# A change to a kernel

A Trainium2 kernel in raw Bass. Each change is traced through the code before it is run; then its result is given, and at the end why.

## The inputs

From the reference program:

~~~python
D_MODEL = 1024
BATCH = 1
SEQ = 256
DEPTH = 2
EPS = 1e-6
D_FF = 2816
CONV_WIDTH = 4
D_RG = D_MODEL // 2
RG_BLOCKS = 8
RG_C = 8.0
ML_HEADS = 4
D_ML = D_MODEL // 2
ML_HEAD_DIM = D_ML // ML_HEADS
ML_CHUNK = 128
D_AB_IN = 2 * D_RG + 4 * D_ML + 2 * ML_HEADS
NSA_HEADS = 16
NSA_GROUPS = 4
NSA_HEAD_DIM = 64
NSA_KV = NSA_GROUPS * NSA_HEAD_DIM
NSA_WIDTH = NSA_HEADS * NSA_HEAD_DIM
CMP_BLOCK = 32
CMP_STRIDE = 16
CMP_HIDDEN = 256
SEL_BLOCK = 64
SEL_TOPN = 8
WINDOW = 256
NSA_QBLOCK = 64
NSA_BRANCHES = 3
D_NSA_IN = NSA_WIDTH + 6 * NSA_KV + NSA_BRANCHES * NSA_HEADS
FORCED_SCORE = 1e6
N_EVEN = (DEPTH + 1) // 2
N_ODD = DEPTH // 2
DEPTH_2 = 1
CTX_LEN = 256
GRID_W = 64
POOL_WINDOWS = (2, 4, 8, 16)
POOL_WIDTH = D_MODEL // 2
POOL_GROUP = POOL_WIDTH // len(POOL_WINDOWS)
RET_HEADS = 4
RET_DK = 128
RET_DV = 256
RET_CHUNK = 128
ROPE_BASE = 10000.0
QK_WIDTH = RET_HEADS * RET_DK
V_WIDTH = RET_HEADS * RET_DV
OFF_POOL = 0
OFF_Q = OFF_POOL + POOL_WIDTH
def setup_inputs(seed=0):
    out = dict(first_inputs(seed))
    for name, value in second_inputs(seed + 1).items():
        if name != "x":
            out[name + "_2"] = value
    return out
def setup_inputs(seed=0):
    import zlib
    import numpy as np
    out = dict(_drawn_inputs(seed))
    spreads = {}
    factors = {'rg_b_r': 27.541,
     'rg_b_i': 8.0,
     'ml_conv_b': 5.144,
     'ml_b_i': 64.0,
     'nsa_pe_k': 8.0,
     'nsa_k_b1': 39.263,
     'nsa_v_b1': 7.943,
     'nsa_b_gate': 4.309,
     'norm_mix_g_2': 7.103,
     'norm_ffn_g_2': 36.376,
     'pool_scale_2': 3.134,
     'ret_norm_g_2': 24.036,
     'final_g_2': 7.757}
    for name, (base, spread) in spreads.items():
        noise = np.random.default_rng([zlib.crc32(name.encode()), seed]).standard_normal(out[name].shape)
        drawn = base * np.exp(spread * noise) if base else spread * noise
        out[name] = __import__('jax').numpy.asarray(drawn.astype(out[name].dtype))
    for name, factor in factors.items():
        out[name] = (out[name] * factor).astype(out[name].dtype)
    return out
~~~

## The kernel

This version passes the check below. Parts that the changes do not touch are left out, as marked.

~~~python
import concourse.bass as bass
from concourse import mybir
import numpy as np
from contextlib import ExitStack
F32 = mybir.dt.float32
F32R = mybir.dt.float32r
F16 = mybir.dt.float16
U32 = mybir.dt.uint32
ALU = mybir.AluOpType
ACT = mybir.ActivationFunctionType
AX = mybir.AxisListType
P = 128
# ... lines 13 to 54 left out
    def at(self, n):
        return self.sem, n + self.base
# ... lines 57 to 65 left out
        self.nc, self.tag, self.at, self.end = nc, tag, start, end
# ... lines 67 to 78 left out
class Modulation:
    def __init__(self, kernel):
        self.k = kernel
        self.at = kernel.ring_end + 80384
# ... lines 83 to 109 left out
        at = list(COLUMNS).index(part) + 1
# ... lines 111 to 127 left out
    def keep(self, act, at):
        kept, (self.moved,) = at("condw", 14, 32 * KD + 2), self.k.counters("mod_moved")
        act.wait_ge(*self.ready.at(2))
        for a, b in ((kept[:, 0:32 * KD], self.condw.rearrange("p k s -> p (k s)")), (kept[:, 32 * KD:], self.pick)):
            self.k.nc.scalar.activation(a, b, ACT.Copy).then_inc(self.moved.sem, 1)
        self.condw, self.pick = kept[:, 0:32 * KD].rearrange("p (k s) -> p k s", s=32), kept[:, 32 * KD:]
    def product(self, pe, bank, tile):
        for half in range(2):
            self.k.need(pe, tile + half)
            w = self.k.raw_slot(tile + half)
            for q in range(4):
                last = self.k.nc.tensor.matmul(bank[32 * q:32 * q + 32, :], self.condw[:, 4 * half + q, :], w[:, q * 512:(q + 1) * 512],
                                               start=half == 0, stop=half == 1)
            last.then_inc(self.k.released.sem, 1)
    def row(self, act, bank, row):
        self.k.nc.scalar.activation(row, bank[:, :], ACT.Copy).then_inc(self.copied.sem, 1)
    def turn(self, pe, i, bank, row):
        pe.wait_ge(*self.copied.at(i + 1))
        for c in range(4):
            last = self.k.nc.tensor.matmul(bank[:, 2 * c:2 * c + 2], row[:, c * P:(c + 1) * P], self.pick, start=True, stop=True)
        last.then_inc(self.turned.sem, 1)
    def take(self, act, i, j, bank):
        act.wait_ge(*self.turned.at(i + 1))
        self.k.nc.scalar.activation(self.k.modT[:, 4 * j:4 * j + 4, :], bank[:, 0:8].rearrange("p (c s) -> p c s", s=2), ACT.Copy
# ... lines 152 to 162 left out
        work.at = kernel.ring_end + 80 * 1024
# ... lines 164 to 239 left out
class Kernel:
    def __init__(self, nc, dram, out):
# ... lines 242 to 264 left out
        self.psum = [self.ctx.enter_context(nc.psum_tensor(f"bank{i}", [P, 512], F32)) for i in range(8)]
# ... lines 266 to 268 left out
        self.retired, self.blocks, self.update, self.closing = [], ExitStack(), None, None
# ... lines 270 to 275 left out
        (self.kept,) = self.counters("x_kept")
# ... lines 277 to 313 left out
        at = (n - N_TILES + 4) % RAW * TILE
        return self.raw[:, at:at + TILE]
    def parts(self, n):
        at = (self.highs(n) - (N_TILES - len(WHOLE)) + 1) % SPLIT * TILE
# ... lines 318 to 455 left out
    def keep_dve(self, dve, blocks):
        dve.wait_ge(*self.squared.at(1))
        for b in blocks:
            self.nc.vector.tensor_copy(self.x[:, 2 * b:2 * b + 2, :], self.banked(b)).then_inc(self.kept.sem, 1)
# ... lines 460 to 478 left out
    def sums_pe(self, pe, bank):
        pe.wait_ge(*self.reduced.at(1))
        self.nc.tensor.matmul(self.psum[bank][:, 0:T], self.ones, self.red, start=True, stop=True
                              ).then_inc(self.summed.sem, 1)
    def root_act(self, act, bank):
        act.wait_ge(*self.summed.at(1))
        self.nc.scalar.activation(self.R, self.psum[bank][:, 0:T], ACT.Sqrt, scale=1.0 / D, bias=self.eps
# ... lines 486 to 490 left out
    def columns_pe(self, pe, bank, turned):
        pe.wait_ge(*self.root.at(1))
        for t in range(TT):
            last = self.nc.tensor.transpose(self.psum[bank][:, t * P:(t + 1) * P], self.R[:, t * P:(t + 1) * P], self.ident)
        last.then_inc(turned.sem, 1)
    def columns_dve(self, dve, bank, turned, made):
        dve.wait_ge(*turned.at(1))
        self.nc.vector.tensor_copy(self.rcol.unsqueeze(2),
                                   self.psum[bank][:, 0:T].rearrange("p (t n) -> p t n", t=TT)[:, :, 0:1]
# ... lines 500 to 509 left out
    def end_update(self, spread=True):
        self.product_done.base += KD // 2 - (self.closing is not None)
        self.added.base += KD
        if spread:
            self.xhigh.base += KD
            self.xlow.base += KD
            self.kept.base += KD // 2
# ... lines 517 to 536 left out
        nc, ps = self.nc, self.psum
# ... lines 538 to 562 left out
        @self.block.tensor
        def _(pe):
            pe.wait_ge(*filled.at(3))
            for n in range(12):
                nc.tensor.matmul(ps[0][:, 0:P], self.ones, self.ones, start=True, stop=True)
            pe.wait_ge(*here.at(32))
            pe.wait_ge(*left.at(16))
            for b in range(KD // 2):
                if b == 2:
                    pe.wait_ge(*right.at(16))
                for k in (2 * b, 2 * b + 1):
                    for t in range(TT):
                        last = nc.tensor.transpose(ps[4 + b][:, (k % 2) * T + t * P:(k % 2) * T + (t + 1) * P],
                                                   x_in[:, t, k * P:(k + 1) * P], self.ident)
                last.then_inc(self.product_done.sem, 1)
            for n in range(4):
                nc.tensor.matmul(ps[0][:, 0:P], self.ones, self.ones, start=True, stop=True)
        self.update = ("copy", 4, None)
    def ffn(self, g0, gain, part, beside=None, skip=0, early=None):
        nc, ps = self.nc, self.psum
        v_, s_ = nc.vector, nc.scalar
        first = g0 == self.first
        gain = self.gains[:, gain, :]
        work = Arena(nc, f"ffn{g0}", self.ring_end + 4 * skip, self.keep)
        sq = work("sq", KD * T).rearrange("p (k t) -> p k t", k=KD)
        sg = work("silu", 2 * T).rearrange("p (c t) -> p c t", c=2)
        work.at += (192 - work.at + self.base) % 256
        hs = []
        for s in range(2):
            hs.append(tuple(work(f"h{s}{n}", 2 * T, dt=F32R).rearrange("p (c t) -> p c t", c=2) for n in ("high", "low")))
        h0 = tuple(Arena(nc, f"ffn{g0}first{n}", self.ring_end + 4 * skip + at, self.keep)("h", 2 * T, dt=F32R)
                   .rearrange("p (c t) -> p c t", c=2) for n, at in (("high", 0), ("low", 8 * T)))
        scaled, upped, silu, made, hhigh, hlow = self.counters("ffn_gate", "ffn_up", "ffn_silu", "ffn_h", "ffn_hhigh", "ffn_hlow")
        mod = self.modulation
        N = FFN_GROUPS
        i0 = FIRST_GROUP[part]
        each = len(COLUMNS[part]) // (N - 1 - i0)
        columns = lambda i: COLUMNS[part][each * (i - i0):each * (i - i0 + 1)] if i >= i0 else ()
        TURNS = (N - 3) // 2
        tile_a = lambda i: g0 + (3 * i - 1 if i else 0)
        tile_b = lambda i: tile_a(i) + 1
        tile_d = lambda i: g0 + 3 * i + 4 if i < N - 1 else g0 + 3 * N - 1
        bank = lambda i, up: ps[2 * (i % 2) + up]
        pair = lambda i, up: bank(i, up)[:, :].rearrange("p (c t) -> p c t", c=2)
        @self.block.sync
        def _(sp):
            if beside:
                beside.sync(sp)
            if first:
                self.loads(sp, g0, end=g0 + RAW)
                self.load_constants(sp)
            else:
                self.loads(sp, g0 + FFN_TILES, end=g0 + RAW + 1)
                sp.wait_ge(*self.added.at(KD))
            mod.load_rows(sp, part)
            if early:
                early(sp)
            for i in range(1, N - 1):
                self.loads(sp, g0 + FFN_TILES, end=max(g0 + 3 * i + 4, self.next_load))
                for n in columns(i):
                    mod.load_column(sp, n)
            self.loads(sp, g0 + FFN_TILES)
        @self.block.gpsimd
        def _(pool):
            if first:
                self.next_low = g0 + 3
                pool.wait_ge(self.low_done.sem, 3)
            self.make_lows(pool, g0 + FFN_TILES)
        @self.block.tensor
        def _(pe):
            def gate_up(i, second, loop):
                n = tile_b(i) if second else tile_a(i)
                fine = first and i == 0
                if not fine:
                    self.need_half(pe, n, 3 * loop)
                high, low = self.parts(n)
                for k in range(4):
                    if k == 2 and not fine:
                        self.need(pe, n, 3 * loop)
                    kk = k + 4 * second
# ... lines 643 to 648 stand in the diff
                        pe.wait_ge(*self.first_low.at(k + 1 + 3 * second))
                    elif fine:
                        self.need(pe, n)
                    for c in range(4):
                        at = slice(k * 512 + c * P, k * 512 + (c + 1) * P)
                        last = self.product(bank(i, c // 2)[:, (c % 2) * T:(c % 2 + 1) * T], (high[:, at], low[:, at]),
                                            [x[:, kk, :] for x in self.xT], kk == 0 and c % 2 == 0, kk == KD - 1 and c % 2 == 1)
                last.then_inc(self.released.sem, 1)
            def down(i, loop, start, stop):
                n = tile_d(i)
                self.need(pe, n, 3 * loop)
                high, low = self.parts(n)
                pe.wait_ge(*hlow.at(loop + (i + 1)))
                for j in range(KD):
                    for f in range(2):
                        at = slice(f * D + j * P, f * D + (j + 1) * P)
                        last = self.product(ps[4 + j // 2][:, (j % 2) * T:(j % 2 + 1) * T], (high[:, at], low[:, at]),
                                            [x[:, f, :] for x in (h0 if start else hs[i % 2])], start and f == 0 and j % 2 == 0,
                                            stop and f == 1 and j % 2 == 1)
                    if stop and j % 2 and j < KD - 1:
                        last.then_inc(self.product_done.sem, 1)
                last.then_inc(self.released.sem, 1)
            def group(i, loop=0):
                gate_up(i, 0, loop)
                gate_up(i, 1, loop)
                if i == 1:
                    pe.wait_ge(*self.kept.at(4))
                if i:
                    down(i - 1, loop, i == 1, False)
            gate_up(0, 0, 0)
            gate_up(0, 1, 0)
# ... lines 680 to 685 stand in the diff
                    self.settle_pace(bank(2, 0)[:, 0:P])
                for i in (2, 3):
                    group(i, turns * 2)
            group(N - 1)
            if beside:
                pe.wait_ge(*hlow.at(N))
                beside.tensor(pe)
            down(N - 1, 0, False, True)
        @self.block.scalar
        def _(act):
            if first:
                for b in range(2):
                    self.spread_act(act, gain, (2 * b, 2 * b + 1))
                    for k in (2 * b, 2 * b + 1):
                        act.wait_ge(*(self.first_in[k] if k < 3 else self.loaded[0]).at(16))
                        at = slice(k * 512, (k + 1) * 512)
                        s_.activation(self.parts(g0)[0][:, at], self.raw_slot(g0)[:, at], ACT.Copy
                                      ).then_inc((self.first_high if k < 3 else self.high_done).sem, 1)
                self.spread_act(act, gain, range(4, KD))
                for i in (1, 2):
                    act.wait_ge(*self.loaded[i].at(16))
                    for k in range(4):
                        at = slice(k * 512, (k + 1) * 512)
                        s_.activation(self.parts(g0 + i)[0][:, at], self.raw_slot(g0 + i)[:, at], ACT.Copy
                                      ).then_inc((self.first_high if k < 3 else self.high_done).sem, 1)
            else:
                self.spread_act(act, gain)
            if not first:
                self.make_high(act, g0 + 2)
            self.banked_squares_act(act, sq)
            def step(i, loop=0):
                h = h0 if i == 0 else hs[i % 2]
                self.make_high(act, self.ahead(tile_a(i)), loop)
                if i == 0:
                    if first:
                        self.make_high(act, self.ahead(tile_b(i)))
                    self.root_act(act, 4)
                    if not first:
                        self.make_high(act, self.ahead(tile_b(i)))
                act.wait_ge(*scaled.at(loop * 2 + (i + 1)))
                s_.activation(sg, pair(i, 0), ACT.Silu).then_inc(silu.sem, 1)
                if i:
                    self.make_high(act, self.ahead(tile_b(i)), loop)
                act.wait_ge(*made.at(loop * 2 + (i + 1)))
                s_.activation(h[0], pair(i, 1), ACT.Copy).then_inc(hhigh.sem, 1)
                if i:
                    self.make_high(act, self.ahead(tile_d(i - 1)), loop)
            step(0)
            step(1)
            if first:
                self.prepare_scalar(act)
            mod.make_rows(act, part)
            with act.Fori(0, TURNS) as turns:
                for i in (2, 3):
                    step(i, turns)
            if beside:
                beside.scalar_rows(act)
            step(N - 1)
            if beside:
                beside.scalar_columns(act)
        @self.block.vector
        def _(dve):
            if first:
                high, low = self.parts(g0)
                for b in range(2):
                    self.sum_dve(dve, b)
                    self.low_dve(dve, b, gain)
                    for k in (2 * b, 2 * b + 1):
                        at = slice(k * 512, (k + 1) * 512)
                        if k < 3:
                            dve.wait_ge(*self.first_high.at(k + 1))
                        else:
                            dve.wait_ge(self.high_done.sem, 1)
                        v_.tensor_tensor(low[:, at], self.raw_slot(g0)[:, at], high[:, at].bitcast(F32), ALU.subtract
                                         ).then_inc((self.first_low if k < 3 else self.low_done).sem, 1)
                for b in (2, 3):
                    self.sum_dve(dve, b)
                    self.low_dve(dve, b, gain)
                for i in (1, 2):
                    high, low = self.parts(g0 + i)
# ... lines 766 to 812 left out
        self.update, self.closing = ("half", 4, None), tile_d(N - 1)
# ... lines 814 to 922 left out
    def ab(self):
        nc, ps, G = self.nc, self.psum, G_AB
# ... lines 925 to 935 left out
        work.at = self.constants_end
# ... lines 937 to 952 left out
        def over(name, at, n, parts=P, dt=F32):
# ... lines 954 to 976 left out
        BANK = [0, 1, 2, 4, 3, 7, 0, 1, 2, 4, 0, 1, 2, 4, 0, 1, 2, 4, 0, 1]
        bank = lambda n: ps[BANK[n]]
        last_in = lambda n: max([m for m in range(n) if BANK[m] == BANK[n]], default=None)
        GB, HB = (7, 3, 5, 6), (5, 6, 7, 5)
        mnP, cumP, frP = ps[5][0:4, 0:T], ps[5][0:4, T:2 * T], ps[6][0:4, 0:T]
        rcP, dnP, ssP = (ps[7][:, 8 * i:8 * i + 8] for i in range(3))
        pair = lambda p: ps[GB[p]][:, :].rearrange("p (c t) -> p c t", c=2)
        uP = [ps[(2, 4)[c // 2]][:, (c % 2) * T:(c % 2 + 1) * T] for c in range(4)]
        tanh = [ps[b][:, :].rearrange("p (c t) -> p c t", c=2) for b in (2, 4)]
        scanned = [ps[b][:, :].rearrange("p (c t) -> p c t", c=2) for b in (0, 1)]
        @self.block.sync
        def _(sp):
            self.loads(sp, G + 17)
        @self.block.gpsimd
        def _(pool):
            g_ = nc.gpsimd
            pool.wait_ge(*mod.summed.at(mod.sums(COLUMNS["1A"][-1] + 1)))
            g_.memset(xa[:, :, 0:3], 0.0).then_inc(z.sem, 1)
            g_.memset(qk[:, :, 0:3], 0.0).then_inc(z.sem, 1)
            g_.memset(v1[:, :, :, 128:129], 1.0).then_inc(z.sem, 1)
            g_.memset(ones, 1.0).then_inc(z.sem, 1)
            self.make_lows(pool, G + AB_RG + 1 - SPLIT)
            pool.wait_ge(*xch.at(1))
            g_.tensor_tensor(xc_parts[1], xc, xc_parts[0].bitcast(F32), ALU.subtract).then_inc(xcl.sem, 1)
            self.make_lows(pool, G + 17)
        @self.block.tensor
        def _(pe):
            def unit(n):
                if last_in(n) is not None:
                    pe.wait_ge(*conv.at(last_in(n) + 1))
                w = self.ring_tile(pe, G, AB_IN[n // 2], n % 2 == 0)
                self.stationary_cols(bank(n)[:, 0:T], w, n % 2, self.xT, pe if n == 0 else None,
                                     lambda: self.ring_tile(pe, G, AB_IN[n // 2])).then_inc(done.sem, 1)
                if n % 2:
                    self.give_back(AB_IN[n // 2])
            def rows_half(n, half, between={}):
                if half == 0:
                    pe.wait_ge(*(u2.at(1) if n == 16 else hs.at(4)))
                tile = AB_IN[n - 8 + half]
                for k in range(4 * half, 4 * half + 4):
                    w = self.ring_tile(pe, G, tile, k % 4 < 2)
                    if k in between:
                        between[k]()
                    for t in range(TT):
                        last = self.mm(bank(n + t)[:, :], self.cut(self.xT, slice(None), k, slice(t * P, (t + 1) * P)),
                                       self.cut(w, slice(None), slice((k % 4) * 512, (k % 4 + 1) * 512)), k == 0, k == KD - 1)
                        if k == KD - 1:
                            last.then_inc(done.sem, 1)
                self.give_back(tile)
            def scores(h):
                if h == 0:
                    pe.wait_ge(*silus.at(8))
                    pe.wait_ge(*colsr.at(1))
                else:
                    pe.wait_ge(*(pready.at(1) if h == 3 else e1.at(2 * h)))
                b = ps[HB[h]]
                self.settle(nc.tensor.matmul(b[:, 0:256], qc[:, 4 + h, 0:P], qc[:, h, :], start=True, stop=True))
                nc.tensor.matmul(b[:, 256:384], qc[:, 4 + h, P:T], qc[:, h, P:T], start=True, stop=True
                                 ).then_inc(sdone.sem, 1)
            def out_tile(i):
                w = self.ring_tile(pe, G, AB_OUT[i])
                for j in range(KD):
                    for kk in range(2):
                        at = kk * D + j * P
                        k = 2 * i + kk
                        last = self.mm(ps[4 + j // 2][:, (j % 2) * T:(j % 2 + 1) * T], self.cut(w, slice(None), slice(at, at + P)),
                                       [y[:, k, :] for y in (yA if k < 4 else yB)], k == j % 2 == 0, k == KD - 1 and j % 2 == 1)
                    if i == 3 and j % 2 and j < KD - 1:
                        last.then_inc(self.product_done.sem, 1)
                if i < 3:
                    self.give_back(AB_OUT[i])
                return last
            unit(0)
            unit(1)
            pe.wait_ge(*wsplit.at(2))
            pe.wait_ge(*self.kept.at(1))
            for k in range(KD):
                last = self.mm(ps[5][0:36, 0:T], self.cut(wif_parts, slice(None), k), self.cut(self.xT, slice(None), k),
                               k == 0, k == KD - 1)
            last.then_inc(ifs.sem, 1)
# ... lines 1057 to 1062 stand in the diff
            self.columns_pe(pe, 6, turned_r)
            unit(6)
            unit(7)
            unit(8)
            unit(9)
            w = self.ring_tile(pe, G, AB_RG)
            pe.wait_ge(*conv.at(6))
            pe.wait_ge(*xcl.at(1))
            for p in range(4):
                if p == 2:
                    pe.wait_ge(*made_r.at(1))
                    pe.wait_ge(*r4.at(1))
                for i in range(2):
                    c = 2 * (p % 2) + i
                    last = self.mm(ps[GB[p]][:, i * T:(i + 1) * T], self.cut(w, slice(None), slice((4 * (p // 2) + c) * P,
                                   (4 * (p // 2) + c + 1) * P)), self.cut(xc_parts, slice(None), c), True, True)
                last.then_inc(gates.sem, 1)
            self.give_back(AB_RG)
            unit(10)
            unit(11)
            unit(12)
            pe.wait_ge(*sig.at(4))
            for n, rw in enumerate((al, mn)):
                for t in range(TT):
                    last = nc.tensor.transpose(ps[5][:, 8 * n + 4 * t:8 * n + 4 * t + 4], rw[:, t * P:(t + 1) * P], self.ident[0:4, 0:4])
            last.then_inc(turned.sem, 1)
            for n in (13, 14):
                for h in (2 * n - 26, 2 * n - 25):
                    last = nc.tensor.matmul(ps[6 + h // 2][:, (h % 2) * T:(h % 2 + 1) * T], sel[:, h * P:(h + 1) * P], ex,
                                            start=True, stop=True)
                last.then_inc(mrow.sem, 1)
                unit(n)
            unit(15)
            for h in range(3):
                scores(h)
            rows_half(16, 0)
            scores(3)
            rows_half(16, 1)
            def weighted_values(h):
                b = ps[HB[h]]
                self.settle(nc.tensor.matmul(b[:, 0:129], big[:, h, 0:P], v1[:, 0, h, :], start=True, stop=True))
                nc.tensor.matmul(b[:, 256:385], big[:, h, P:T], v1[:, 0, h, :], start=True, stop=False)
                nc.tensor.matmul(b[:, 256:385], big[:, h, T:T + P], v1[:, 1, h, :], start=False, stop=True
                                 ).then_inc(pv.sem, 1)
            def first_values():
                pe.wait_ge(*vmade.at(2))
                pe.wait_ge(*pready.at(4))
                for h in range(3):
                    weighted_values(h)
            def last_values():
                pe.wait_ge(*hn.at(1))
                weighted_values(3)
            rows_half(18, 0, {1: first_values, 2: last_values})
            rows_half(18, 1)
            pe.wait_ge(*ydone.at(3))
            pe.wait_ge(*hn.at(4))
            pe.wait_ge(*comb.at(1))
            out_tile(0)
            pe.wait_ge(*n3.at(2))
            for c in range(4):
                for t in range(TT):
                    last = nc.tensor.transpose(ps[c // 2][:, (c % 2) * T + t * P:(c % 2) * T + (t + 1) * P],
                                               xs[:, t, c * P:(c + 1) * P], self.ident)
            last.then_inc(turn2.sem, 1)
            out_tile(1)
            pe.wait_ge(*ylow.at(2))
            out_tile(2)
            pe.wait_ge(*ylow.at(4))
            out_tile(3).then_inc(self.released.sem, 1)
        @self.block.scalar
        def _(act):
            def tap(n):
                act.wait_ge(*freed.at(n + 1))
                src = xa[:, n, 0:T] if n < 4 else qk[:, n - 4, 0:T]
                s_.activation(bank(n)[:, 0:T], src, ACT.Identity, scale=taps[:, n, 0:1], bias=taps[:, n, 4:5]).then_inc(tapped.sem, 1)
            def high(n):
                self.make_high(act, self.ahead(G - 1, n + 1))
            self.spread_act(act, gain)
            self.banked_squares_act(act, sq)
            high(2)
# ... lines 1143 to 1207 left out
            for t in range(TT):
                act.wait_ge(*done.at(17 + t))
                s_.activation(v1[:, t, :, 0:128], bank(16 + t)[:, :].rearrange("p (h d) -> p h d", h=4), ACT.Copy,
# ... lines 1211 to 1226 left out
            for t in (1, 0):
                act.wait_ge(*done.at(20))
                s_.activation(bank(18 + t)[:, :], bank(18 + t)[:, :], ACT.Sigmoid, scale=self.rcol[:, t:t + 1]).then_inc(omade.sem, 1)
# ... lines 1230 to 1238 left out
        def _(dve):
# ... lines 1240 to 1246 left out
            def evict(n):
                dve.wait_ge(*done.at(n + 1))
                dst = xa[:, n, 3:] if n < 4 else qk[:, n - 4, 3:] if n < 12 else ga[:, n - 12, :]
                v_.tensor_tensor(dst, bank(n)[:, 0:T], self.R, ALU.mult).then_inc(freed.sem, 1)
            def convolve(n):
                dve.wait_ge(*tapped.at(n + 1))
                src, dst = (xa[:, n, :], xc[:, n, :]) if n < 4 else (qk[:, n - 4, :], qc[:, n - 4, :])
                acc = bank(n)[:, 0:T]
# ... lines 1255 to 1342 left out
            for t in (1, 0):
                for h in range(4):
                    ins = v_.scalar_tensor_tensor(xs[:, t, h * P:(h + 1) * P], bank(18 + t)[:, h * P:(h + 1) * P],
# ... lines 1346 to 1354 left out
        self.update, self.closing = ("one", 4, None), G + AB_OUT[3]
# ... lines 1356 to 1371 left out
    def nsa(self):
        nc, ps, G = self.nc, self.psum, G_NSA
# ... lines 1374 to 1381 left out
        work.at = self.nsa_small_end
# ... lines 1383 to 1393 left out
        Vbd = work("Vbd", 2 * 512).rearrange("p (a h d) -> p a h d", a=2, h=8)
        Sc = work("Sc", TT * 256).rearrange("p (t h n) -> p t h n", t=TT, h=16)
        cs = work("cs", 96)
        cPT = work("cPT", 512).rearrange("p (a t) -> p a t", a=2)
        SB = [work(f"SB{i}", 768).rearrange("p (b n) -> p b n", b=2) for i in range(4)]
        PT = [work(f"PT{i}", 768).rearrange("p (b n) -> p b n", b=2) for i in range(2)]
        nm = [work(f"nm{i}", 4) for i in range(4)]
        sums = [work(f"sums{i}", 4) for i in range(4)]
        coef = [work(f"coef{i}", 4) for i in range(4)]
        gw_parts = tuple(work(f"gw{n}", 384, dt=F32R).rearrange("p (k n) -> p k n", k=KD) for n in ("high", "low"))
        grows, gturn, done, fd, z, gsplit, gsum, gated, turned_r, made_r, vdone, vready = self.counters(
            "nsa_gate_rows", "nsa_gates_turned", "nsa_done", "nsa_freed", "nsa_zero", "nsa_gw", "nsa_gates", "nsa_gates_ready",
            "nsa_root_turned", "nsa_root_column", "nsa_v", "nsa_v_ready")
        hdone, hrows, hturn, hready, c2, kready, c4, vbd, cscore, cexp, cpt, cpte, mxs, csum, repl = self.counters(
            "cm_hidden", "cm_rows", "cm_rows_turned", "cm_gelu", "cm_k2", "cm_k", "cm_R", "cm_vbd",
            "cm_scores", "cm_exp", "cm_turned", "cm_PT", "cm_max", "cm_scaled", "cm_repl")
        (sscaled,) = self.counters("at_scaled_dve")
        sco, masked, sexp, scoef, sscale, stn, spa, spd, spv, ohigh, olow = self.counters(
            "at_scores", "at_masked", "at_exp", "at_coef", "at_scaled", "at_turned", "at_PT_act", "at_PT_dve", "at_values",
            "at_o_high", "at_o_low")
        positions, = self.counters("nsa_positions")
        gain = self.gains[:, 4, :]
        TILE_OF = [0, 1, 2, 3, 4, 9, 10, 11]
        BANK = [0, 1, 2, 3, 5, 6, 7] + [n % 4 for n in range(11)]
        bank = lambda n: ps[BANK[n]]
        before = lambda n: max([m for m in range(n) if BANK[m] == BANK[n]], default=-1)
        steps = [(c, br) for c in range(8) for br in range(2)]
        NS = len(steps)
        @self.block.sync
        def _(sp):
            self.loads(sp, G + 18)
        @self.block.gpsimd
        def _(pool):
            g_ = nc.gpsimd
            pool.wait_ge(*self.added.at(KD))
            self.clear_retired()
            g_.memset(causal[:, P:T], 0.0).then_inc(z.sem, 1)
            for i in range(2):
                g_.memset(XP[i][1][:, 64, :], 0.0).then_inc(z.sem, 1)
                g_.memset(hid[i].rearrange("p c g n -> p (c g n)"), 0.0).then_inc(z.sem, 1)
            g_.memset(kbd.rearrange("p a b n -> p (a b n)"), 0.0).then_inc(z.sem, 1)
            self.make_lows(pool, G + 2)
            pool.wait_ge(*small.at(16 * 9))
            for i in range(2):
                pool.wait_ge(*fd.at(2 * i + 2))
                for m in range(2):
                    at = pe_[:, 16 * i + 8 * m:16 * i + 8 * m + 8].unsqueeze(1).to_broadcast([P, 64, 8])
                    g_.tensor_tensor(XP[i][m][:, 0:64, :], X[i].rearrange("p g (n j) -> p (g n) j", j=8), at, ALU.add
                                     ).then_inc(positions.sem, 1)
            self.make_lows(pool, G + 12)
            for n in range(NS):
                pool.wait_ge(*scoef.at(n + 1))
                for b, t, cut in ((0, 0, slice(0, P)), (0, 1, slice(P, 384)), (1, 0, slice(0, P))):
                    w = SB[n % 4][:, b, cut]
                    last = g_.tensor_scalar(w, w, coef[n % 4][:, 2 * t + b:2 * t + b + 1], 1.0, ALU.mult, ALU.mult)
                last.then_inc(sscale.sem, 1)
            self.make_lows(pool, G + 18)
        @self.block.tensor
        def _(pe):
            def project(n):
                if before(n) >= 0:
                    pe.wait_ge(*fd.at(before(n) + 1))
                w = self.ring_tile(pe, G, TILE_OF[n // 2], n % 2 == 0)
                self.stationary_cols(bank(n)[:, 0:T], w, n % 2, self.xT, pe if n == 0 else None,
                                     lambda: self.ring_tile(pe, G, TILE_OF[n // 2])).then_inc(done.sem, 1)
                if n % 2:
                    self.give_back(TILE_OF[n // 2])
            def hidden():
                for jj in range(16):
                    for i in range(2):
                        w = self.ring_tile(pe, G, 5 + i + 2 * (jj // 8))
                        at = (jj % 8) * 256
                        blk = XP[i][jj // 8][:, jj // 8:jj // 8 + 64, jj % 8]
                        last = self.mm(ps[5][64 * i:64 * i + 64, 0:256], blk, w[:, at:at + 256], jj == 0, jj == 15)
                    if jj % 8 == 7:
                        for i in range(2):
                            self.give_back(5 + i + 2 * (jj // 8))
                last.then_inc(hdone.sem, 1)
            for n in range(8):
                project(n)
                if n == 3:
                    pe.wait_ge(*self.kept.at(1))
# ... lines 1476 to 1481 stand in the diff
            pe.wait_ge(*made_r.at(1))
            pe.wait_ge(*gsplit.at(2))
            for k in range(KD):
                last = self.mm(ps[4][0:48, 0:T], self.cut(gw_parts, slice(None), k), self.cut(self.xT, slice(None), k),
                               k == 0, k == KD - 1)
            last.then_inc(gsum.sem, 1)
            pe.wait_ge(*fd.at(5))
            pe.wait_ge(*z.at(6))
            pe.wait_ge(*positions.at(4))
            hidden()
            project(10)
            pe.wait_ge(*grows.at(1))
            for t in range(TT):
                last = nc.tensor.transpose(ps[4][:, T + t * 48:T + (t + 1) * 48], grow[:, t * P:(t + 1) * P], self.ident[0:48, 0:48])
            last.then_inc(gturn.sem, 1)
            pe.wait_ge(*fd.at(7))
            pe.wait_ge(*hrows.at(1))
            for hc in range(2):
                last = nc.tensor.transpose(ps[7][:, hc * P:(hc + 1) * P], hrow[:, hc * P:(hc + 1) * P], self.ident)
            last.then_inc(hturn.sem, 1)
            project(11)
            pe.wait_ge(*hready.at(1))
            pe.wait_ge(*fd.at(6))
            for hc in range(2):
                last = self.mm(ps[6][:, 256:320], w2[:, hc, 0:128], hid[0][:, hc, :, :].rearrange("p g n -> p (g n)"),
                               hc == 0, hc == 1)
            last.then_inc(c2.sem, 1)
            project(12)
            pe.wait_ge(*kready.at(2))
            pe.wait_ge(*fd.at(12))
            for t in range(TT):
                for c in range(8):
                    at = t * 256 + c * 32
                    last = self.mm(ps[5][:, at:at + 32], qT[:, c, t * P:(t + 1) * P],
                                   kbd[:, c // 4, :, :].rearrange("p b n -> p (b n)"), True, True)
            last.then_inc(cscore.sem, 1)
            project(13)
            project(14)
            pe.wait_ge(*repl.at(2))
            for a in range(2):
                for hc in range(2):
                    rep = hidR[:, a, hc, :, :].rearrange("p r n -> p (r n)")
                    last = self.mm(ps[6][:, a * 64:(a + 1) * 64], rep, w2[:, hc, 128:192], hc == 0, hc == 1)
            last.then_inc(c4.sem, 1)
            project(15)
            def scores(n):
                c, br = steps[n]
                if n:
                    pe.wait_ge(*masked.at(n))
                else:
                    pe.wait_ge(*fd.at(16))
                    pe.wait_ge(*csum.at(1))
                for t in range(TT):
                    for b in range(2):
                        rows = slice(64 * b, 64 * b + 64)
                        last = nc.tensor.matmul(ps[4 + b][:, 0:P] if t == 0 else ps[4 + b][:, P:384],
                                                qT[rows, c, t * P:(t + 1) * P], kT[br][rows, c // 4, 0:(t + 1) * P],
                                                start=True, stop=True)
                last.then_inc(sco.sem, 1)
            def compressed_turn():
                pe.wait_ge(*csum.at(1))
                pe.wait_ge(*hready.at(2))
                for a in range(2):
                    for t in range(TT):
                        last = nc.tensor.transpose(ps[7][:, (2 * a + t) * P:(2 * a + t + 1) * P],
                                                   Sc[:, t, 8 * a:8 * a + 8, :].rearrange("p h n -> p (h n)"), self.ident)
                last.then_inc(cpt.sem, 1)
            pe.wait_ge(*fd.at(14))
            self.moving_cols(pe, [ps[1 + t][:, :] for t in range(TT)], G, 12, self.xT, vdone,
                             between={2: lambda: scores(0), 4: lambda: scores(1), 5: compressed_turn, 6: lambda: scores(2)})
            def turn(n):
                pe.wait_ge(*sscale.at(n + 1))
                pe.wait_ge(*sscaled.at(n + 1))
                if n:
                    pe.wait_ge(*spa.at(n))
                    pe.wait_ge(*spd.at(n))
                else:
                    pe.wait_ge(*cpte.at(1))
                    pe.wait_ge(*vbd.at(2))
                for b in range(2):
# ... lines 1562 to 1672 left out
        def _(dve):
# ... lines 1674 to 1681 left out
            def unit(n):
                dve.wait_ge(*done.at(n + 1))
                b = bank(n)
# ... lines 1685 to 1781 left out
        self.update, self.closing = ("one", 4, None), G + 17
# ... lines 1783 to 1800 left out
    def settle_pace(self, out):
        square = self.ident.bitcast(F16)[:, 0:P]
        for _ in range(2):
            self.nc.tensor.matmul(out, square, square, start=True, stop=True)
# ... lines 1805 to 1810 left out
    def second(self):
        nc, ps, G = self.nc, self.psum, G_SECOND
# ... lines 1813 to 1816 left out
        def at(name, kb, cols, dt=F32):
            return Arena(nc, f"mix2_{name}", self.ring_end + 1024 * kb - 64 * (kb >= 16), self.keep)(name, cols, dt=dt)
# ... lines 1819 to 1842 left out
        S = at("S", 72, 2048).rearrange("p (s h e) -> p s h e", s=2, h=4)
# ... lines 1844 to 1852 left out
        both, shaped, lgy, lge, lgr = self.counters("s2_root_both", "s2_shaped", "s2_lgy", "s2_lge", "s2_lg")
# ... lines 1854 to 1874 left out
        def _(pe):
# ... lines 1876 to 1984 left out
            self.settle_pace(ps[1][:, 256:384])
# ... lines 1986 to 2267 left out
        self.update, self.closing = ("gate", 4, self.modT[:, 16:24, 0]), G + OUT + 3
    def peer(self):
        nc, ps, G, mod = self.nc, self.psum, G_PEER, self.modulation
# ... lines 2271 to 2294 left out
        at = lambda name, kb, cols: Arena(nc, f"peerT_{name}", self.ring_end + 1024 * kb - 64 * (kb >= 16), self.keep)(name, cols)
# ... lines 2296 to 2383 left out
        def _(pe):
# ... lines 2385 to 2457 left out
            for n in range(N):
                if n < TURN_AT and n % 8 == 0:
                    self.settle_pace(ps[2][:, 0:P])
                up(n)
                if n == TURN_AT:
# ... lines 2463 to 2469 left out
                    self.settle_pace(ps[7][:, 256:384])
# ... lines 2471 to 2481 left out
                if n == X_AT:
# ... lines 2483 to 2488 left out
                    self.settle_pace(ps[2][:, 0:P])
# ... lines 2490 to 2840 left out
        both = np.concatenate([w_gu[:, 256 * i:256 * (i + 1)], w_gu[:, D_FF + 256 * i:D_FF + 256 * (i + 1)]], 1)
# ... lines 2842 to 2983 left out
~~~

## The check

Each version is built for the chip and then run in the instruction-level simulator with its race detector on. The run must end, and the outputs must be finite and agree with the reference within bounds. A version can fail by a data race, a semaphore race, a deadlock, NaN or inf, wrong values, a read of memory that it has not written, or a refusal by the build. The simulator fills memory that was never written with NaN and refuses most reads of bytes that still belong to an earlier tile. The race detector takes semaphore waits and drains, with what follows from them, as order. Queue order serves between TensorE's matmuls and transposes, except in the row-tile case below; on another engine it does not order a compute instruction's write after an earlier compute instruction's read, whatever the distance. It also counts as data races, when nothing orders them, two engines on one PSUM bank and 32-partition quadrant, reads included; two matmuls from different row tiles of one tiling mode into one bank and quadrant; and two Pool instructions in which different Q7 cores both read or both write the same 16 partitions, the cores being counted from each operand's start partition. A wait on an engine's compute instruction covers its earlier compute instructions. Most reads of SBUF or PSUM bytes last written under another tensor's name are refused, padding included.

## Change 1, to the kernel above

~~~diff
--- before.py
+++ after.py
@@ -643,6 +643,8 @@
                     if first and i == 1 and kk == 3:
                         pe.wait_ge(*self.kept.at(1))
                         self.sums_pe(pe, 4)
+                        pe.wait_ge(*self.kept.at(2))
+                        self.settle_pace(ps[5][:, 0:P])
                     if i == 0:
                         pe.wait_ge(*self.xlow.at(kk + 1))
                     if fine and k < 3:
@@ -680,6 +682,7 @@
             if not first:
                 pe.wait_ge(*self.kept.at(1))
                 self.sums_pe(pe, 4)
+                self.settle_pace(bank(1, 0)[:, 0:P])
             group(1)
             with pe.Fori(0, TURNS) as turns:
                 if first:
@@ -1057,6 +1060,7 @@
             unit(2)
             pe.wait_ge(*self.kept.at(4))
             self.sums_pe(pe, 6)
+            self.settle_pace(bank(3)[:, 0:P])
             unit(3)
             unit(4)
             unit(5)
@@ -1476,6 +1480,8 @@
                     self.sums_pe(pe, 4)
                 if 3 <= n < 6:
                     pe.wait_ge(*self.kept.at(n - 1))
+                if n == 3:
+                    self.settle_pace(ps[5][:, 0:P])
             self.columns_pe(pe, 4, turned_r)
             project(8)
             project(9)
~~~

### Trace

1. Hunks in order.
 - `gate_up`, only for `first and i == 1 and kk == 3`: adds a wait on `kept.at(2)`, then two matmuls into `ps[5][:, 0:P]`.
 - `ffn`, not first: after `sums_pe(pe, 4)`, two matmuls into `bank(1, 0)`, which is `ps[2 * 1 + 0]` = ps[2].
 - `ab`: after `sums_pe(pe, 6)`, two matmuls into `bank(3)`, where BANK[3] = 4, so ps[4].
 - `nsa`: at n == 3, two matmuls into ps[5], placed after `kept.at(n - 1)`.
 No semaphore is incremented, no buffer is allocated.

2. The instruction itself. `settle_pace` reads `self.ident.bitcast(F16)[:, 0:P]` as both operands and writes with `start=True, stop=True`. The identity is 128 fp32 columns, so 256 fp16 halves; 128 are taken. fp32 1.0 is 0x3F800000, whose halves read as 0 and 1.875, so the products are finite. The output is 128 x 128 fp32, 512 bytes of a 2 KiB bank. The same helper already runs into `bank(2, 0)` in this loop and elsewhere. The identity has been read by `nc.tensor.transpose(..., self.ident)` in the opening block, before any of the four places, so it is written. Operands and output are legal.

3. Hunk 1: does ps[5] still hold x? The opening block transposes x into `ps[4 + b]`, so ps[5] holds block b = 1. `keep_dve` copies `self.banked(b)` to `self.x` and adds one per block; with blocks in order, value 2 means ps[4] and ps[5] are copied. ScalarE's readers, `spread_act` and then `banked_squares_act`, stand before the copy, since `keep_dve` begins with `dve.wait_ge(*self.squared.at(1))`. The printed `sum_dve` and `low_dve` are earlier on VectorE. The call listing the blocks is left out.

4. Hunk 1: may the extra wait close a cycle? PE passes it after `sums_pe(pe, 4)`, so the root can proceed while PE stands there. `gate_up(0, 0, 0)` and `gate_up(0, 1, 0)` have ended, so ScalarE's step(0) has its inputs: `make_high` for the tiles ahead, `root_act(act, 4)`, then `scaled.at(1)`. None of these needs the end of `gate_up(1, ...)`. The old code waits for `kept.at(4)` in `group` with i == 1, only slightly later. A cycle would need VectorE to put the second copy behind its work on group 1; those VectorE lines are left out, and nothing printed shows it.

5. Hunk 1: does the start flag harm the open accumulation? Group 1 accumulates in ps[2] and ps[3]. The Trainium skill states that the first matmul of a group clears written-bits over its own 2 KiB bank and quadrants only, so ps[5] clears nothing there. Afterwards `down(0)` writes ps[5] with start at f == 0 and j == 2, which is j % 2 == 0, so the filler is overwritten. No reader stands between.

6. Hunk 2: who used ps[2] before? Group 0 uses ps[0] and ps[1]. Earlier readers belong to the previous stage. PE has waited for `xlow.at(kk + 1)` up to 8 in `gate_up(0, ...)`, and for `kept.at(1)`, which follows `squared`. These cover earlier ScalarE and VectorE instructions, so stale readers are ordered. `group(1)` then begins ps[2] with `kk == 0 and c % 2 == 0`; TensorE queue order serves between the two.

7. Hunk 3: ps[4] held x block 0 and is free, because `pe.wait_ge(*self.kept.at(4))` stands two lines above. The sums went to ps[6], and the input gates are in ps[5], so their readers are not met. Units 0, 1 and 2 use banks 0, 1 and 2. Unit 3 follows into ps[4] with no earlier user: `last_in(3)` is None. `unit(3)` calls `stationary_cols`, whose body is left out; it must start its own group, as the bank previously held x.

8. Hunk 4: n = 3 waits for `kept.at(2)` before the filler, by the printed `if 3 <= n < 6`. ps[5] is block 1. project(4) has BANK 5 and writes the same bank right afterwards under the same wait; `before(4)` is -1. Root sums sit in ps[4], so `root_act` reading ps[4] is another bank. Nothing reads ps[5] until `fd` for unit 4, after project(4).

9. Row tiles: each filler spans all 128 rows and columns, so no two row tiles meet in a bank.

10. Weighing: the riskiest access is ps[5] in hunk 1 while x may still be read there; `pe.wait_ge(*self.kept.at(2))` closes it, given copies in block order. The remaining doubt is the unseen VectorE order behind that wait. The forecast is a pass.

Verdict before the run: it passes the check (chance of passing: 87 in 100).

### Result

The version passed the check. It also gave the right result on a Trainium2 chip.

## Why change 1 passed

A near version failed with a data race:

~~~text
PsumBankConflict: PSUM bank conflict (core 0): PE WRITE(bank5) and the earlier DVE READ(bank5) both use PSUM bank 5, partitions 0-31, and nothing orders them: the earlier instruction is DVE instruction #450 and engine PE is only synchronized with DVE instructions through #449.
Prior Instruction I-7066 : DVE TensorCopy wait:S[x_squared]>=5 out=[dt.float32@keep_x_52_set+512:[[2048, 128], [1, 512]]] in=[dt.float32@bank5_set:[[512, 128], [1, 512]]]  update:S[x_kept]++1
[cut]
~~~

From that version to this one:

~~~diff
--- before.py
+++ after.py
@@ -1479,7 +1479,8 @@
                     pe.wait_ge(*self.kept.at(1))
                     self.sums_pe(pe, 4)
-                    self.settle_pace(ps[5][:, 0:P])
                 if 3 <= n < 6:
                     pe.wait_ge(*self.kept.at(n - 1))
+                if n == 3:
+                    self.settle_pace(ps[5][:, 0:P])
             self.columns_pe(pe, 4, turned_r)
             project(8)
~~~

The easiest place to break is the `nsa` filler. It writes `ps[5][:, 0:P]` while bank 5 may still hold a block of x that VectorE copies out in `keep_dve`. At n == 3 the line `pe.wait_ge(*self.kept.at(n - 1))` waits for kept 2, and the `if n == 3:` filler stands after it.

The near version issued the same `settle_pace(ps[5][:, 0:P])` directly after `sums_pe(pe, 4)`, when PE had waited only for `self.kept.at(1)`. Its message names the pair: a PE write of bank 5 and the DVE `TensorCopy` I-7066, which reads bank5 and updates `x_kept`. That copy is DVE instruction #450, and PE was synchronized only through #449. Kept 1 therefore covers the copy before it, and kept 2 the bank 5 copy.

The rule is the PSUM skill page's: two engines must not touch one bank and 32-partition quadrant at once, so the order must come from a semaphore. The message enforces it. The first-`ffn` filler into ps[5] has its own `pe.wait_ge(*self.kept.at(2))`; the fillers into ps[2] and ps[4] follow `xlow` waits and `kept.at(4)`.

The trace in hindsight. The forecast was right. Step 8 decided it: the filler follows the printed kept 2 wait, and the near version's message shows the cost of kept 1 alone. No printed line makes a step false. Step 3 assumed copies in block order, with the block list left out; the message supports it for the failing place, where kept 1 left the bank 5 copy uncovered. Step 4 left open whether VectorE's unseen order could close a cycle at the new kept 2 wait; the run ended, so that is settled. Step 7 relied on the unseen body of `stationary_cols`; the correct output makes a fresh start there likely. Step 6 rested partly on unseen earlier readers of ps[2], and the run reported no conflict.

To carry over. When a filler matmul is added into a PSUM bank that another engine is still copying out block by block, check that the semaphore value waited on before it, in program order, counts the copy of that very bank and not only the first one.
